# A change to a kernel

A Trainium2 kernel in raw Bass. Each change is traced through the code before it is run; then its result is given, and at the end why.

## The inputs

From the reference program:

~~~python
D_MODEL = 1024
BATCH = 1
SEQ = 256
DEPTH = 2
DEC_BATCH = 8
DEC_SEQ = 4
PAST_LEN = 2048
PAGE_SIZE = 128
N_EVEN = (DEPTH + 1) // 2
N_ODD = DEPTH // 2
CHUNK = 128
EPS = 1e-6
A_HEADS = 4
A_DK = 128
A_DV = 256
A_WIDTH = A_HEADS * A_DV
B_HEADS = 16
B_HEADDIM = 64
B_WIDTH = B_HEADS * B_HEADDIM
B_GROUPS = 2
B_STATE = 128
B_CONV = 4
B_CONV_DIM = B_WIDTH + 2 * B_GROUPS * B_STATE
C_HEADS = 8
C_DK = 128
C_DV = 256
C_WIDTH = C_HEADS * C_DV
ROPE_BASE = 10000.0
D_FF = 2816
FFN_CONV = 3
A_IN = 2 * A_HEADS * A_DK + A_WIDTH + 2 * A_HEADS + A_WIDTH
B_IN = B_WIDTH + B_CONV_DIM + B_HEADS
EVEN_IN = A_IN + B_IN
EVEN_MIX = A_WIDTH + B_WIDTH
ODD_IN = 2 * C_HEADS * C_DK + 2 * C_WIDTH
kernel_name = 'mlstm_ssd_retention_convffn_hybrid_step'
~~~

The reference program's inputs, by name, type and shape:

~~~text
x_prompt: float32 [1, 256, 1024]
x_sample: float32 [8, 4, 1024]
state_mlstm_C: float32 [1, 8, 4, 128, 256]
state_mlstm_n: float32 [1, 8, 4, 128]
state_mlstm_m: float32 [1, 8, 4]
state_ssd_conv: float32 [1, 8, 3, 1536]
state_ssd_h: float32 [1, 8, 16, 64, 128]
state_ret_S: float32 [1, 8, 8, 128, 256]
state_ffn_conv: float32 [2, 8, 2, 5632]
norm_mix_g: float32 [2, 1024]
norm_ffn_g: float32 [2, 1024]
norm_final_g: float32 [1024]
even_w_in: float32 [1, 1024, 5656]
mlstm_igate_b: float32 [1, 4]
mlstm_fgate_b: float32 [1, 4]
mlstm_norm_g: float32 [1, 1024]
ssd_conv_w: float32 [1, 4, 1536]
ssd_conv_b: float32 [1, 1536]
ssd_dt_bias: float32 [1, 16]
ssd_A_log: float32 [1, 16]
ssd_D: float32 [1, 16]
ssd_norm_g: float32 [1, 1024]
even_w_out: float32 [1, 2048, 1024]
odd_w_in: float32 [1, 1024, 6144]
ret_norm_g: float32 [1, 2048]
odd_w_out: float32 [1, 2048, 1024]
ffn_w_up: float32 [2, 1024, 5632]
ffn_conv_w: float32 [2, 3, 5632]
ffn_conv_b: float32 [2, 5632]
ffn_w_down: float32 [2, 2816, 1024]
~~~

## The kernel

This version passes the check below. Parts that the changes do not touch are left out, as marked.

~~~python
import math
from contextlib import ExitStack
import numpy as np
import concourse.bass as bass
from concourse import mybir
F32 = mybir.dt.float32
F32R = mybir.dt.float32r
ALU = mybir.AluOpType
ACT = mybir.ActivationFunctionType
P = 128
D = 1024
KD = D // P
TP, NB, TS = 256, 8, 4
NS = NB * TS
T = TP + NS
EPS = 1e-6
AH, AV = 4, 256
CH, CV = 8, 256
BH, BP, BG = 16, 64, 2
HG = BH // BG
# ... lines 21 to 28 left out
PAIRS, SI0 = BH // 2, 3
# ... lines 30 to 35 left out
BLK = 2 * P + P + NS
# ... lines 37 to 50 left out
    tiles, start, at = [], {}, 0
# ... lines 52 to 69 left out
def parts():
# ... lines 71 to 83 left out
def plan_banks():
# ... lines 85 to 149 left out
    for i in range(PAIRS):
        for h in (2 * i + 2, 2 * i + 3):
            if h < BH:
# ... lines 153 to 227 left out
CONSTS = {}
_at = 0
for _name, _w in (("ident", P), ("ones", P), ("drop", BLK), ("dist", BLK), ("own", NB * NS), ("mine", NB),
# ... lines 231 to 244 left out
for _t, _k0, _k1 in parts():
# ... lines 246 to 252 left out
def build(nc, xin, wts, consts, starts, vecs, sconv, fconv, c_in, r_in, h_in,
          y_out, c_out, cp_out, m_out, sconv_out, h_out, hp_out, r_out, rp_out, f_out):
    ctx = ExitStack()
    with ctx:
# ... lines 257 to 263 left out
            def take(self, name, shape, dt=F32):
                t = nc.alloc_sbuf_tensor_at(name, shape, dt, offset=self.at)
                self.at += (int(np.prod(shape[1:])) * 4 + 31) // 32 * 32
                assert self.at <= top, name
                return t
# ... lines 269 to 295 left out
        E = att.take("E", [P, 2, BLK])
        Sp = att.take("Sp", [P, 2, BLK])
# ... lines 298 to 314 left out
        st_a = st + [early.take(f"st{i}", [P, 4, AV + 1]) for i in (3, 4)]
        assert early.at <= conv.at
        ml = Area(att.at)
        qT = ml.take("qT", [P, AH, T])
        kT = ml.take("kT", [P, AH, T])
        vA = ml.take("vA", [P, 3, AH, AV + 1])
        y2 = Area(att.at)
        YH = y2.take("YH", [P, 8, T], F32R)
        YL = y2.take("YL", [P, 8, T], F32R)
        up = Area(y2.at)
        assert ffn.at <= up.at
        upH = up.take("upH", [P, KD, T], F32R)
        upL = up.take("upL", [P, KD, T], F32R)
        even = Area(max(ml.at, y2.at))
        xbcT = even.take("xbcT", [P, XB, T])
        zT = even.take("zT", [P, 8, T])
        cols = even.take("cols", [P, 3, 2 * P])
        adec = even.take("adec", [P, AH, NB])
        sdec = even.take("sdec", [P, NB, BH])
        nMS = even.take("nMS", [P, BLK], F32R)
        acS = even.take("acS", [P, BLK], F32R)
        identR = even.take("identR", [P, P], F32R)
        foldR = even.take("foldR", [P, NS], F32R)
        drop = nc.alloc_sbuf_tensor_at("drop", [P, BLK], F32R, offset=at_cst + 4 * CONSTS["drop"][0])
        rsm = even.take("rsm", [P, 6, 16])
        rw = Area(conv.at)
        slab = rw.take("slab", [P, 2, T])
# ... lines 342 to 349 stand in the diff
        sd = Area(keep.at)
        cm = sd.take("cm", [P, BG, NB, NS])
        bnat = sd.take("bnat", [P, 3, BG, P])
        itmp = sd.take("itmp", [P, GW])
        xws = sd.take("xws", [P, D], F32R)
        bst = sd.take("bst", [P, BG, P], F32R)
        sd.at = max(sd.at, conv.at)
        xdt = sd.take("xdt", [P, 3, D])
        assert sd.at <= at_num
        sd = Area(at_num)
        bm = sd.take("bm", [P, NB, BG, P], F32R)
        sts = [sd.take(f"sts{i}", [P, GW])[:] for i in range(SSLOTS - 4)]
        sts += [hF[:, 2 * i:2 * i + 2, :].rearrange("p a t -> p (a t)")[:, 0:GW] for i in range(4)]
        assert sd.at <= att.at
        sd = Area(at_num)
        rst2 = sd.take("rst2", [P, BG, T])
        sd = Area(att.at)
        pst = nc.alloc_sbuf_tensor_at("pst", [P, 2, GW], F32, offset=sd.at)
        E2 = sd.take("E2", [P, 4, BLK])
        cbm = sd.take("cbm", [P, BG, BLK])
        assert sd.at <= ml.at
        odd = Area(att.at)
        rqT = odd.take("rqT", [P, CH, T])
        rkT = odd.take("rkT", [P, CH, T])
        at_rvA = odd.at
        rvA = odd.take("rvA", [P, CH, 3, CV])
        st_r = st + [odd.take(f"st{i}r", [P, 4, AV + 1]) for i in (3, 4)]
# ... lines 377 to 383 left out
        def const(name):
            at, w = CONSTS[name]
            return cst[:, at:at + w]
        def v(name, i=0, p=P):
            return vec[0:p, VECS[name][0] + i:VECS[name][0] + i + 1]
        ident, ones, dist = (const(n) for n in ("ident", "ones", "dist"))
        own = const("own").rearrange("p (b l) -> p b l", b=NB)
        mine, fold, pick = const("mine"), const("fold"), const("pick")
# ... lines 392 to 395 left out
        def sem(name):
            return ctx.enter_context(nc.semaphore(name))
        resets_in, kgm_ready, cm_ready = sem("resets_in"), sem("kgm_ready"), sem("cm_ready")
        x_in = [sem(f"x_in{i}") for i in range(2)]
        const_in, table_in, vec_in = sem("const_in"), sem("table_in"), sem("vec_in")
        sst_in, fst_in = sem("sst_in"), sem("fst_in")
        raw_in = [sem(f"raw_in{i}") for i in range(RING)]
        st_in = [sem(f"st_in{i}") for i in range(SLOTS)]
        st_out = [sem(f"st_out{i}") for i in range(SLOTS)]
        sts_in = [sem(f"sts_in{i}") for i in range(SSLOTS)]
        sts_out = [sem(f"sts_out{i}") for i in range(SSLOTS)]
        pout_out = [sem(f"pout_out{i}") for i in range(2)]
        pst_out, fout_out, small_out, y_stored = (sem(n) for n in ("pst_out", "fout_out", "small_out", "y_stored"))
        act_step, dve_step, pool_step = sem("act_step"), sem("dve_step"), sem("pool_step")
        hi_ready, lo_ready, mid_read = sem("hi_ready"), sem("lo_ready"), sem("mid_read")
        gemm_done, mix_done = sem("gemm_done"), sem("mix_done")
        gemm_dve, ssq_ready, tap_done = sem("gemm_dve"), sem("ssq_ready"), sem("tap_done")
        mix_act, mix_dve = sem("mix_act"), sem("mix_dve")
        blank = sem("blank")
        x_ready, sq_ready, rstd_ready = sem("x_ready"), sem("sq_ready"), sem("rstd_ready")
        xhi_ready, xlo_ready = sem("xhi_ready"), sem("xlo_ready")
        zeroed, fill_done, tail_done, conv_done = (sem(n) for n in ("zeroed", "fill_done", "tail_done", "conv_done"))
        silu_done, hid_ready, hidhi_ready, hidlo_ready = (sem(n) for n in ("silu_done", "hid_ready", "hidhi_ready", "hidlo_ready"))
        row_dve, row_act, slab_ready = sem("row_dve"), sem("row_act"), sem("slab_ready")
        exp_ready, drop_ready, qm_ready = sem("exp_ready"), sem("drop_ready"), sem("qm_ready")
        var_ready, inv_ready, yn_ready = sem("var_ready"), sem("inv_ready"), sem("yn_ready")
        yhi_ready, ylo_ready = sem("yhi_ready"), sem("ylo_ready")
        xws_ready, e_ready, xw_ready = sem("xws_ready"), sem("e_ready"), sem("xw_ready")
        dec_ready, bm_ready = sem("dec_ready"), sem("bm_ready")
        zq_ready, sq2_ready, srs_ready, yg_ready = (sem(n) for n in ("zq_ready", "sq2_ready", "srs_ready", "yg_ready"))
        rope_ready, y_ready, si_ready = sem("rope_ready"), sem("y_ready"), sem("si_ready")
# ... lines 427 to 433 stand in the diff
        class Steps:
            def __init__(self, eng, own_sem):
                self.eng, self.own, self.count, self.last = eng, own_sem, {}, None
            def do(self, ins, s=None):
                s = self.own if s is None else s
                self.count[s.name] = self.count.get(s.name, 0) + 1
                ins.then_inc(s, 1)
                self.last = (s, self.count[s.name])
            def settle(self):
                self.eng.wait_ge(*self.last)
        def wait_tile(eng, t):
            eng.wait_ge(gemm_done, t + 1)
        def wait_tile_empty(eng, t):
            eng.wait_ge(gemm_dve, t + 1)
        def wait_job(eng, name):
            eng.wait_ge(mix_done, JOB[name] + 1)
        def wait_empty(eng, name):
            n = JOB[name]
            eng.wait_ge(mix_act if JOBS[n][1] == "act" else mix_dve, JOB_EMPTIED[n])
        def wait_read(eng, c):
            kind, n = CHUNK_READ[c]
            eng.wait_ge(gemm_done if kind == "tile" else mid_read, n)
        def smp(ap):
            return ap[:, TP:T].rearrange("p (b t) -> p b t", b=NB)
        def padded(ap, w, at=0):
            s = at + w + TP
            return ap[:, s:s + NB * (w + TS)].rearrange("p (b t) -> p b t", b=NB)
        def bc(ap, axis, n):
            a = ap.unsqueeze(axis)
            return a.broadcast_to([*a.shape[:axis], n, *a.shape[axis + 1:]])
# ... lines 464 to 485 left out
        def _(sp):
# ... lines 487 to 499 left out
            def heads(kind, count, first, w):
                for h in range(count):
# ... lines 502 to 504 left out
                    for x in range(2):
                        n = 2 * hg + x
                        wait_empty(sp, f"{kind}ss{h}.{4 * x + 3}")
                        dst, _ = state_dram(n, True)
                        sp.dma_start(dst, state(n)[:, :, 0:w]).then_inc(st_out[n % SLOTS], 16)
# ... lines 510 to 512 left out
            def heads_r():
                def store(h, x):
                    n = 2 * (AH + h) + x
                    wait_empty(sp, f"rss{h}.{4 * x + 3}")
                    dst, _ = state_dram(n, True)
                    sp.dma_start(dst, state(n)[:, :, 0:CV]).then_inc(st_out[n % SLOTS], 16)
# ... lines 519 to 539 left out
            for i in range(2):
                half = slice(i * KD // 2, (i + 1) * KD // 2)
# ... lines 542 to 549 left out
            sp.dma_start(resets[0:BH], starts).then_inc(resets_in, 16)
# ... lines 551 to 592 left out
        def _(pe):
            mm = nc.tensor.matmul
            def tiles(ts, rhs, operand=None, k0=0, k1=None):
# ... lines 596 to 600 left out
                for k in range(k0, k1):
                    if operand is not None:
                        pe.wait_ge(operand[0], operand[1] + k + 1)
                    for t in ts:
# ... lines 605 to 611 left out
                        mm(out, h, xh, start=(k == 0), stop=False)
                        mm(out, h, xl, start=False, stop=False)
                        last = mm(out, lo, xh, start=False, stop=(k == K - 1))
# ... lines 615 to 628 left out
            def claim(key):
                assert CLAIMS[turn_of[0]] == key, (key, CLAIMS[turn_of[0]])
                turn_of[0] += 1
                before = BEFORE[key]
                if before is not None:
                    (wait_empty if before in JOB else wait_tile_empty)(pe, before)
                return mb(key)
            def free_bank(name):
                return claim(name)
            def norm(n):
                out = free_bank(f"norm{n}")[:, 0:T]
                pe.wait_ge(ssq_ready, n + 1)
                mm(out, ones, hF[:, 0, :], start=True, stop=True).then_inc(mix_done, 1)
            def operand_of(n):
                return lambda k: (H[n][0][:, k, :], H[n][1][:, k, :])
            def turn(name, src):
                out = free_bank(name)
                for g, (a, n) in enumerate(((0, P), (P, P), (TP, NS))):
                    last = nc.tensor.transpose(out[0:n, g * P:(g + 1) * P], src[:, a:a + n], ident)
                last.then_inc(mix_done, 1)
            def turn_back(name, src):
                out = free_bank(name)
                for g in range(2):
                    nc.tensor.transpose(out[:, g * P:(g + 1) * P], src(g), ident)
                mm(out[:, TP:T], src(2), pick, start=True, stop=True).then_inc(mix_done, 1)
            def scores(out, k, q):
# ... lines 655 to 665 stand in the diff
                q, k = qk(h)
                if kind == "r":
                    pe.wait_ge(rope_ready, CH + h + 1)
                out = free_bank(f"{kind}sc{h}")
                scores(out, k, q).then_inc(mix_done, 1)
                turn(f"{kind}kn{h}", k)
            def middle(kind, h, hg, va, w, ahead):
                s = Sp[:, hg % 2, :]
                out = free_bank(f"{kind}oi{h}")
                pe.wait_ge(qm_ready, hg + 1)
                for b in range(NB):
                    n = 2 * hg + b // 4
                    pe.wait_ge(st_in[n % SLOTS], 16 * (n // SLOTS + 1))
                    last = mm(out[QUAD[b % 4], 0:w], qTm[:, hg % 2, b, :], state(n)[:, b % 4, 0:w],
                              start=(b < 4), stop=(b >= 4))
                last.then_inc(mix_done, 1)
                wait_empty(pe, f"{kind}sc{h}")
                out = free_bank(f"{kind}o0{h}")
                mm(out[:, 0:w], s[:, 0:P], va(0), start=True, stop=True).then_inc(mix_done, 1)
                out = free_bank(f"{kind}o1{h}")
                mm(out[:, 0:w], s[:, P:TP], va(0), start=True, stop=False)
                mm(out[:, 0:w], s[:, TP:TP + P], va(1), start=False, stop=True).then_inc(mix_done, 1)
                out = free_bank(f"{kind}sp{h}")
                wait_empty(pe, f"{kind}kn{h}")
                mm(out[:, 0:w], kg[:, hg % 2, 0, :], va(0), start=True, stop=False)
                mm(out[:, 0:w], kg[:, hg % 2, 1, :], va(1), start=False, stop=True).then_inc(mix_done, 1)
# ... lines 692 to 694 left out
                for quad in QUAD:
                    last = mm(out[quad, 0:w], s[0:NS, TP + P:BLK], va(2)[0:NS], start=True, stop=True)
                last.then_inc(mix_done, 1)
# ... lines 698 to 700 left out
                for b in range(m - 1, NB, m):
                    out = free_bank(f"{kind}ss{h}.{b}")
                    for i in range(m):
                        last = mm(out[:, i * even:(i + 1) * even], kgm[STACK, b - m + 1 + i, :], vst[STACK, 0:even],
                                  start=True, stop=True)
                    last.then_inc(mix_done, 1)
# ... lines 707 to 720 left out
                norm(n)
                for i in range(2, 2 * KF):
                    tiles([t0 + i], operand_of(n))
                for i in range(KD):
                    tiles([START[f"down{l}"] + i], lambda k: (HH[:, k, :], HL[:, k, :]),
                          (hidlo_ready, KF * l) if i == 0 else None)
            def qk_a(h):
                return qT[:, h, :], kT[:, h, :]
            def gate_columns():
                pe.wait_ge(slab_ready, 1)
                for s in range(2):
                    turn(f"col{s}", slab[:, s, :])
                out = free_bank("adec")
                for h in range(AH):
                    last = mm(out[:, h * NB:(h + 1) * NB], ident[0:AH, h:h + 1].broadcast_to([AH, P]),
                              rsm[0:AH, 2, 0:NB], start=True, stop=True)
                last.then_inc(mix_done, 1)
                out = free_bank("sdec")
                mm(out[:, 0:NB * BH], ones[0:BH, :], dg[0:BH, :, :].rearrange("p b h -> p (b h)"),
                   start=True, stop=True).then_inc(mix_done, 1)
            pe.wait_ge(blank, 1)
            for _ in range(WARM):
                mm(banks[0][:, 0:T], rstd[:, 0:P], rstd[:], start=True, stop=True)
            tiles([T0, T0 + 1], operand_of(0), (xlo_ready, 0))
            for t in range(T0 + 2, START["even_out"]):
                if t == COLS:
# ... lines 747 to 753 stand in the diff
                    row_max(2)
                tiles([t], operand_of(0))
                if t == T0 + 2:
                    pe.wait_ge(const_in, 16)
                    norm(0)
                if 9 <= t <= 16:
                    wait_tile_empty(pe, t - 1)
                    turn(f"v{t - 9}", vT[:, (t - 9) % 2, :])
            heads("a", AH, 0, qk_a, lambda g, h: vA[:, g, h, :], AV + 1)
            pe.wait_ge(silu_done, XB)
            for g in range(BG):
                out = free_bank(f"cb{g}")
                scores(out, xbcT[:, 8 + g, :], xbcT[:, 10 + g, :]).then_inc(mix_done, 1)
            for g in range(BG):
                turn(f"bn{g}", xbcT[:, 8 + g, :])
            def sbc(h):
                log_rows(f"sbc{h}", acS, h)
            sbc(0)
            sbc(1)
            for i in range(3):
                turn(f"xn{i}", xbcT[:, i, :])
            back("a", AH - 1, AH - 1)
            def sy(i):
                out = free_bank(f"sy{i}")
                pe.wait_ge(e_ready, 2 * i + 2)
                pair = [(slice(e * BP, (e + 1) * BP), slice((2 * i + e) * BP, (2 * i + e + 1) * BP), E2[:, (2 * i + e) % 4, :])
                        for e in range(2)]
                for half, x, e in pair:
                    mm(out[half, 0:TP], xdt[:, 0, x], e[:, 0:TP], start=True, stop=False)
                for half, x, e in pair:
                    mm(out[half, P:TP], xdt[:, 1, x], e[:, TP:TP + P], start=False, stop=False)
                for half, x, e in pair:
                    last = mm(out[half, TP:T], xdt[0:NS, 2, x], e[0:NS, TP + P:BLK], start=False, stop=True)
                last.then_inc(mix_done, 1)
            def si(g):
                out = free_bank(f"si{g}")
                pe.wait_ge(cm_ready, 1)
                for b in range(NB):
                    n = g * NB + b
                    pe.wait_ge(sts_in[n % SSLOTS], 16 * (n // SSLOTS + 1))
                    last = mm(out[QUAD[b % 4], :], cm[:, g, b, :], sts[n % SSLOTS], start=(b < 4), stop=(b >= 4))
                last.then_inc(mix_done, 1)
            def sx(g):
                out = free_bank(f"sx{g}")
                pe.wait_ge(si_ready, g + 1)
                for i in range(4):
                    last = mm(out[:, i * NS:(i + 1) * NS], itmp[:, i * P:(i + 1) * P], fold, start=True, stop=True)
                last.then_inc(mix_done, 1)
            def sp_(g):
                sl = slice(g * GW, (g + 1) * GW)
                out = free_bank(f"sp{g}")
                mm(out[:, :], bnat[:, 0, g, :], xdt[:, 0, sl], start=True, stop=False)
                mm(out[:, :], bnat[:, 1, g, :], xdt[:, 1, sl], start=False, stop=True).then_inc(mix_done, 1)
            def su(g, b):
                sl = slice(g * GW, (g + 1) * GW)
                out = free_bank(f"su{g}.{b}")
                mm(out[:, :], bm[STACK, b, g, :], xws[STACK, sl], start=True, stop=True).then_inc(mix_done, 1)
            for i in range(PAIRS):
                for h in (2 * i + 2, 2 * i + 3):
                    if h < BH:
# ... lines 814 to 838 left out
            for g in range(BG):
                out = free_bank(f"sn{g}")
                for i in range(4):
                    pe.wait_ge(sq2_ready, 4 * g + i + 1)
                    last = mm(out[:, 0:T], ones, xbcT[:, 4 * g + i, :], start=(i == 0), stop=(i == 3))
                last.then_inc(mix_done, 1)
# ... lines 845 to 852 left out
            def intra(h):
# ... lines 854 to 856 left out
                for b in range(NB):
                    n = 2 * hg + b // 4
                    pe.wait_ge(st_in[n % SLOTS], 16 * (n // SLOTS + 1))
                    last = mm(out[QUAD[b % 4], 0:w], qTm[:, hg % 2, b, :], state(n)[:, b % 4, 0:w],
                              start=(b < 4), stop=(b >= 4))
                last.then_inc(mix_done, 1)
# ... lines 863 to 865 left out
                mm(out[:, 0:w], Sp[:, hg % 2, 0:P], rvA[:, h, 0, :], start=True, stop=True).then_inc(mix_done, 1)
            def chunk_products(h):
                hg, w, s = AH + h, CV, Sp[:, (AH + h) % 2, :]
                out = free_bank(f"ro1{h}")
                mm(out[:, 0:w], s[:, P:TP], rvA[:, h, 0, :], start=True, stop=False)
                mm(out[:, 0:w], s[:, TP:TP + P], rvA[:, h, 1, :], start=False, stop=True).then_inc(mix_done, 1)
                out = free_bank(f"rsp{h}")
                wait_empty(pe, f"rkn{h}")
                mm(out[:, 0:w], kg[:, hg % 2, 0, :], rvA[:, h, 0, :], start=True, stop=False)
                mm(out[:, 0:w], kg[:, hg % 2, 1, :], rvA[:, h, 1, :], start=False, stop=True).then_inc(mix_done, 1)
            def sample_out(h):
                hg, w = AH + h, CV
                out = free_bank(f"ros{h}")
                for quad in QUAD:
                    last = mm(out[quad, 0:w], Sp[0:NS, hg % 2, TP + P:BLK], rvA[0:NS, h, 2, :], start=True, stop=True)
                last.then_inc(mix_done, 1)
            def updates(h, ends):
# ... lines 883 to 885 left out
                for b in ends:
                    out = free_bank(f"rss{h}.{b}")
                    for i in range(2):
                        last = mm(out[:, i * CV:(i + 1) * CV], kgm[STACK, b - 1 + i, :], vst[STACK, 0:CV],
                                  start=True, stop=True)
                    last.then_inc(mix_done, 1)
# ... lines 892 to 931 left out
        def _(eng):
# ... lines 933 to 935 left out
            def split(upto):
                while at[0] <= min(upto, CHUNKS - 1):
# ... lines 938 to 941 left out
                    s.do(act(wh[:, c % RING, :], raw[:, c % RING, :], ACT.Copy), hi_ready)
                    at[0] += 1
            def rsqrt(dst, src, n, ready):
                s.do(act(dst, src, ACT.Ln, scale=1.0 / n, bias=eps[0:dst.shape[0]]))
                s.settle()
                s.do(act(dst, dst, ACT.Exp, scale=-0.5), ready)
# ... lines 948 to 950 left out
            def high_and_square(n, i):
                if n < 4:
                    s.do(act(H[n][0][:, i, :], xT[:, i, :], ACT.Copy, scale=v(f"norm{n}", i)), xhi_ready)
# ... lines 954 to 966 left out
            def norm(n):
# ... lines 968 to 970 left out
                s.do(act(rstd[:], mb(f"norm{n}")[:, 0:T], ACT.Ln, scale=1.0 / D, bias=eps), mix_act)
                s.settle()
                s.do(act(rstd[:], rstd[:], ACT.Exp, scale=-0.5), rstd_ready)
            def first_tap(n, t, x, width, tap, bias):
                wait_tile_empty(eng, t)
                eng.wait_ge(fill_done, n + 1)
                s.do(act(cy[:, n % 4, 0:width], x[:, 0:width], ACT.Identity, scale=tap, bias=bias), tap_done)
            def y_high(n, dst, src):
                s.do(act(dst, src, ACT.Copy), yhi_ready)
            def weights(kind, h, hg):
# ... lines 981 to 983 left out
                if kind == "a":
# ... lines 985 to 988 left out
                    s.do(act(E[0:NS, sl, TP + P:BLK], b[0:NS, TP + P:BLK], ACT.Exp, bias=cols[0:NS, 2, h:h + 1]), mix_act)
                else:
                    s.do(act(E[:, sl, :], dist, ACT.Exp, scale=LOG_GAMMA[h]), exp_ready)
# ... lines 992 to 996 left out
            def keys(kind, h, hg):
                wait_job(eng, f"{kind}kn{h}")
                b = mb(f"{kind}kn{h}")
                def wk(g, n):
                    if kind == "a":
                        return cols[0:n, g, 96 + h:97 + h]
                    return const("retk")[0:n, g * CH + h:g * CH + h + 1]
                for g in range(2):
                    s.do(act(kg[:, hg % 2, g, :], b[:, g * P:(g + 1) * P], ACT.Copy, scale=wk(g, P)))
                if hg:
                    eng.wait_ge(kgm_ready, hg)
                for dst in (kst[ROW[0]], kst[ROW[2]], kgs[0:NS]):
                    s.do(act(dst, b[0:NS, TP:TP + P], ACT.Copy, scale=wk(2, NS)), mix_act if dst.dtype == F32 else kst_hi)
            def inverse(hg):
# ... lines 1011 to 1013 left out
                s.do(act(sm[:, 6, :], sm[:, 5, :], ACT.Exp, scale=-0.5), inv_ready)
            def heads(kind, count, first, Y, w, values):
# ... lines 1016 to 1018 left out
                if kind == "a":
                    s.do(act(vst[STACK, AV + 1:AV + 2], ones[STACK, 0:1], ACT.Copy, scale=0.0))
                for h in range(count):
# ... lines 1022 to 1025 left out
                    wq = cols[:, 2, 32 + h:33 + h] if kind == "a" else const("retq")[:, h:h + 1]
                    s.do(act(num[:, hg % 2, 2, 0:w], mb(f"{kind}oi{h}")[:, 0:w], ACT.Copy, scale=wq), mix_act)
                    for g in range(2):
                        wait_job(eng, f"{kind}o{g}{h}")
                        s.do(act(num[:, hg % 2, g, 0:w], mb(f"{kind}o{g}{h}")[:, 0:w], ACT.Copy), mix_act)
# ... lines 1031 to 1035 left out
                    s.do(act(pout[:, hg % 2, 0:w], mb(f"{kind}sp{h}")[:, 0:w], ACT.Copy), mix_act)
                    if h:
                        wait_job(eng, f"{kind}ss{h - 1}.{NB - 1}")
                    for row in ROW[0:2]:
                        s.do(act(vst[row, 0:w], values(h), ACT.Copy), vst_hi)
# ... lines 1041 to 1053 left out
            def ffn(l):
                t0 = START[f"up{l}"]
                split(last_chunk(t0 + 1) + 3)
                norm(2 * l + 1)
                def silu(j):
                    eng.wait_ge(conv_done, XB + 2 * KF * l + 2 * j + 1)
                    if j >= 2:
                        eng.wait_ge(hid_ready, KF * l + j - 1)
                    s.do(act(sgate[:, j % 2, 0:304], cy[:, 2 * (j % 2), 0:304], ACT.Silu), silu_done)
                def high(j):
                    eng.wait_ge(hid_ready, KF * l + j + 1)
                    s.do(act(HH[:, j, :], hidF[:, j % 3, :], ACT.Copy), hidhi_ready)
                for i in range(2 * KF + 4):
                    if i < 2 * KF:
                        split(last_chunk(t0 + i) + 3)
                    if 1 <= i <= 2 * KF:
                        m = i - 1
                        n = XB + 2 * KF * l + m
                        if m % 2 and m >= 4:
                            eng.wait_ge(hid_ready, KF * l + m // 2 - 1)
                        first_tap(n, t0 + m, pad[:, n % 4, 1:], 304, v("fcw", (2 * KF * l + m) * 3),
                                  v("fcb", 2 * KF * l + m))
                    if i % 2 and 5 <= i < 2 * KF + 5:
                        high((i - 5) // 2)
                    if i % 2 and 3 <= i < 2 * KF + 3:
                        silu((i - 3) // 2)
                out_tiles(f"down{l}", 2 * l + 2)
# ... lines 1081 to 1086 stand in the diff
                s.do(act(rsm[0:AH, 2, 0:NB], rsm[0:AH, 2, 0:NB], ACT.Exp))
                s.do(act(slab[96:96 + BH, 1, :], rows[0:BH, 2, :], ACT.Exp, scale=-1.0))
                s.do(act(slab[64:64 + BH, 1, :], ac[0:BH, :], ACT.Exp))
                s.do(act(rsm[0:BH, 3, 0:NB], smp(ac[0:BH, :])[:, :, TS - 1], ACT.Exp), row_act)
            def silu_x(i):
                eng.wait_ge(conv_done, i + 1)
                s.do(act(xbcT[:, i, 0:TP], cy[:, i % 4, 0:TP], ACT.Silu))
                s.do(act(smp(xbcT[:, i, :]), padded(cy[:, i % 4, :], W1, -W1)[:, :, W1:], ACT.Silu), silu_done)
            log_and_exp()
            eng.wait_ge(vec_in, 16)
            for i in range(KD):
                if i % (KD // 2) == 0:
                    eng.wait_ge(x_in[i // (KD // 2)], 16)
                s.do(act(hH[:, i, :], xT[:, i, :], ACT.Copy, scale=v("norm0", i)), xhi_ready)
                if i % (KD // 2) == 1:
                    split(i // (KD // 2))
            for i in range(KD):
                s.do(act(hF[:, i, :], xT[:, i, :], ACT.Square), sq_ready)
                if i == 3:
                    split(2)
            split(5)
# ... lines 1108 to 1115 stand in the diff
            def finish(t):
                kind, i = TILES[t][1:3]
                if kind in ("og", "z"):
                    wait_tile_empty(eng, t)
                if kind == "gates":
                    log_and_exp()
                    eng.wait_ge(row_dve, 1)
                    s.do(act(rows[0:AH, 3, :], rows[0:AH, 3, :], ACT.Exp))
                    s.do(act(rows[0:BH, 4, :], rows[0:BH, 4, :], ACT.Exp))
                    s.do(act(rsm[0:BH, 5, 0:1], v("alog", p=BH), ACT.Exp))
                    s.settle()
                    s.do(act(rows[0:AH, 3, :], rows[0:AH, 3, :], ACT.Ln, bias=1.0))
                    s.do(act(rows[0:BH, 4, :], rows[0:BH, 4, :], ACT.Ln, bias=1.0), row_act)
                elif kind == "og":
                    s.do(act(hF[:, i, :], hF[:, i, :], ACT.Sigmoid))
                elif kind == "z":
                    s.do(act(zT[:, i, :], zT[:, i, :], ACT.Silu))
                elif kind == "xbc":
                    first_tap(i, t, pad[:, i % 4, :], 312, v("scw", 4 * i), v("scb", i))
                    if i >= 2:
                        silu_x(i - 2)
            for t in range(T0, START["even_out"]):
                split(last_chunk(t) + 3)
                if TILES[t - 1][1:3] == ("og", 2):
                    gate_exponentials()
                if t > T0:
# ... lines 1142 to 1152 left out
            for g in range(BG):
                wait_job(eng, f"cb{g}")
                b = mb(f"cb{g}")
                s.do(act(cbm[:, g, 0:TP + P], b[:, 0:TP + P], ACT.Copy))
                s.do(act(cbm[0:NS, g, TP + P:BLK], b[0:NS, TP + P:BLK], ACT.Copy), mix_act)
# ... lines 1158 to 1160 left out
            for g in range(BG):
                wait_job(eng, f"bn{g}")
                b = mb(f"bn{g}")
                s.do(act(bnat[:, 0:2, g, :], b[:, 0:TP].rearrange("p (g n) -> p g n", g=2), ACT.Copy))
                s.do(act(bst[ROW[0], g, :], b[0:NS, TP:TP + P], ACT.Copy), bst_hi)
                s.do(act(bst[ROW[2], g, :], b[0:NS, TP:TP + P], ACT.Copy), bst_hi)
                s.do(act(bnat[0:NS, 2, g, :], b[0:NS, TP:TP + P], ACT.Copy), mix_act)
            for h in range(BH):
# ... lines 1169 to 1175 left out
                s.do(act(x[0:NS, TP + P:BLK], b[0:NS, TP + P:BLK], ACT.Exp, bias=cols[0:NS, 2, c:c + 1]), mix_act)
                if h == 1:
                    back("a", AH - 1, y_even)
                if h in (10, 11):
                    eng.wait_ge(xt_ready, 1)
                    s.do(act(xws[ROW[h - 10], :], xt[0:NS, :], ACT.Copy), xst_hi)
            for g in range(BG):
                wait_job(eng, f"sp{g}")
                s.do(act(pst[:, g, :], mb(f"sp{g}")[:, :], ACT.Copy), mix_act)
# ... lines 1185 to 1189 left out
            for g in range(BG):
                wait_job(eng, f"sn{g}")
                s.do(act(rst2[:, g, :], mb(f"sn{g}")[:, 0:T], ACT.Ln, scale=1.0 / GW, bias=eps), mix_act)
                s.settle()
                s.do(act(rst2[:, g, :], rst2[:, g, :], ACT.Exp, scale=-0.5), srs_ready)
# ... lines 1195 to 1211 left out
            def product(name, dst, scale=1.0):
                wait_job(eng, name)
                s.do(act(dst, mb(name)[:, 0:CV], ACT.Copy, scale=scale), mix_act)
# ... lines 1215 to 1221 left out
            for h in range(CH):
# ... lines 1223 to 1230 left out
                product(f"roi{h}", num[:, hg % 2, 2, 0:CV], const("retq")[:, h:h + 1])
# ... lines 1232 to 1240 left out
                for row in ROW[0:2]:
                    s.do(act(vst[row, 0:CV], rvA[0:NS, h, 2, :], ACT.Copy), vst_hi)
# ... lines 1243 to 1257 left out
        def _(eng):
# ... lines 1259 to 1261 left out
            copy = nc.vector.tensor_copy
            at = [0]
            def split(upto):
                while at[0] <= min(upto, CHUNKS - 1):
# ... lines 1266 to 1269 left out
                    do(tt(wl[:, c % RING, :], raw[:, c % RING, :], wh[:, c % RING, :].bitcast(F32), ALU.subtract), lo_ready)
                    at[0] += 1
            def low(n, i):
                eng.wait_ge(xhi_ready, KD * n + i + 1)
                hi, lo = H[n]
                do(stt(out=lo[:, i, :], in0=xT[:, i, :], scalar=v(f"norm{n}", i), in1=hi[:, i, :].bitcast(F32),
                       op0=ALU.mult, op1=ALU.subtract), xlo_ready)
            def out_tiles(phase, n):
                for i in range(KD):
# ... lines 1279 to 1283 left out
                    eng.sem_inc(x_ready, 1)
# ... lines 1285 to 1288 left out
            def scaled(t, dst):
                wait_tile(eng, t)
                do(tt(dst, mb(t)[:, 0:T], rstd[:], ALU.mult), gemm_dve)
# ... lines 1292 to 1298 left out
            def turned(name, dst):
                wait_job(eng, name)
                b = mb(name)
                do(copy(dst(slice(0, 2), P), b[:, 0:TP].rearrange("p (g n) -> p g n", g=2)))
                do(copy(dst(2, NS), b[0:NS, TP:TP + P]), mix_dve)
# ... lines 1304 to 1306 left out
            def front(kind, h, hg):
# ... lines 1308 to 1316 left out
                do(stt(out=Sp[0:NS, sl, TP + P:BLK], in0=b[0:NS, TP + P:BLK], scalar=KSCALE,
                       in1=E[0:NS, sl, TP + P:BLK], op0=ALU.mult, op1=ALU.mult), mix_dve)
# ... lines 1319 to 1331 left out
            def statistics(kind, h, hg):
# ... lines 1333 to 1351 left out
                else:
                    settle()
                    do(copy(sm[:, 4, :], mv[:, :, 1]), var_ready)
            def normalise(kind, h, hg):
# ... lines 1356 to 1359 left out
                else:
                    do(copy(sm[:, 7, :], sm[:, 6, :]))
                settle()
                for g in range(3):
                    do(ts(num[:, sl, g, 0:CV], num[:, sl, g, 0:CV], mv[:, g, 0:1], sm[:, 7, g:g + 1],
                          ALU.subtract, ALU.mult), yn_ready if g == 2 else None)
# ... lines 1366 to 1417 left out
            def gate_rows(t):
                b = mb(t)
                a4, b16 = slice(0, AH), slice(0, BH)
# ... lines 1421 to 1425 left out
                do(tt(dx, b[64:64 + BH, 0:T], rstd[b16], ALU.mult), gemm_dve)
# ... lines 1427 to 1429 left out
                do(ts(dx, dx, v("dtb", p=BH), None, ALU.add))
# ... lines 1431 to 1434 left out
                do(stt(out=lf, in0=fx, scalar=0.0, in1=f3, op0=ALU.min, op1=ALU.subtract))
# ... lines 1436 to 1439 left out
                do(copy(slab[32:32 + BH, 1, :], dt))
# ... lines 1441 to 1447 left out
                do(scan(out=ac[b16, :], data0=kp[b16], data1=rows[b16, 7, :], initial=0.0, op0=ALU.mult, op1=ALU.add))
                settle()
                do(ts(slab[b16, 1, :], ac[b16, :], -1.0, None, ALU.mult))
                a = slab[a4, 0, :]
                do(tt(a, li, cum, ALU.subtract))
                settle()
                do(copy(li, a))
# ... lines 1455 to 1464 left out
                do(copy(ends[:, 0:1], M[:, TP - 1:TP]))
                do(copy(ends[:, 1:NB + 1], smp(M)[:, :, TS - 1]))
                do(ts(nM[a4, :], M, -1.0, None, ALU.mult))
                do(tt(rows[a4, 3, :], cum, M, ALU.add))
                settle()
                do(copy(rsm[a4, 1, 0:1], rows[a4, 3, TP - 1:TP]))
                do(copy(rsm[a4, 1, 1:NB + 1], smp(rows[a4, 3, :])[:, :, TS - 1]))
                do(tt(smp(rows[a4, 4, :]), bc(m0, 2, TS), smp(M), ALU.subtract))
                do(ts(rows[a4, 5, 0:TP], a[:, 0:TP], ends[:, 0:1], None, ALU.subtract))
                do(tt(smp(rows[a4, 5, :]), smp(a), bc(ends[:, 1:NB + 1], 2, TS), ALU.subtract))
                do(tt(rsm[a4, 2, 0:NB], m0, ends[:, 1:NB + 1], ALU.subtract))
                do(ts(rows[b16, 2, 0:TP], ac[b16, 0:TP], ac[b16, TP - 1:TP], None, ALU.subtract))
                do(tt(smp(rows[b16, 2, :]), smp(ac[b16, :]), bc(smp(ac[b16, :])[:, :, TS - 1], 2, TS), ALU.subtract), row_dve)
# ... lines 1478 to 1481 left out
                do(tt(dg[b16], bc(rsm[b16, 3, 0:NB], 2, BH), bc(ident[b16, 0:BH], 1, NB), ALU.mult), slab_ready)
            def gate_columns():
                for c in range(2):
                    wait_job(eng, f"col{c}")
                    at = P + 64 if c else 32
                    wide = BH if c else AH
                    for quad in QUAD[1:]:
                        do(copy(cols[quad, 2, at:at + wide], mb(f"col{c}")[0:NS, TP + at % P:TP + at % P + wide]))
                    turned(f"col{c}", lambda g, p: cols[0:p, g, c * P:(c + 1) * P])
                wait_job(eng, "adec")
                do(copy(adec[:], mb("adec")[:, 0:AH * NB].rearrange("p (h b) -> p h b", h=AH)), mix_dve)
                wait_job(eng, "sdec")
                do(copy(sdec[:], mb("sdec")[:, 0:NB * BH].rearrange("p (b h) -> p b h", b=NB)), mix_dve)
# ... lines 1495 to 1551 left out
            def si(g):
# ... lines 1553 to 1559 left out
                eng.sem_inc(si_ready, 1)
# ... lines 1561 to 1576 left out
            for i in range(PAIRS + 1):
                for h in (2 * i, 2 * i + 1):
                    if h < BH:
                        wait_empty(eng, f"sbc{h}")
                        x, c = E2[:, h % 4, :], cbm[:, h // HG, :]
                        for part in ((slice(0, P), slice(0, TP + P)), (slice(0, NS), slice(TP + P, BLK))):
                            do(tt(x[part], x[part], c[part], ALU.mult),
                               e_ready if part[0].stop == NS else None)
# ... lines 1585 to 1591 left out
                if i == SI0 + 1:
                    settle()
                    eng.wait_ge(small_out, 32)
                    do(tt(xt[0:NS, :].rearrange("p (h e) -> p h e", h=BH), xdt[0:NS, 2, :].rearrange("p (h e) -> p h e", h=BH),
                          bc(cols[0:NS, 2, P + 96:P + 96 + BH], 2, BP), ALU.mult), xt_ready)
# ... lines 1597 to 1602 left out
            for g in range(2):
                x = xdt[:, g, :].rearrange("p (h e) -> p h e", h=BH)
                do(tt(x, x, bc(cols[:, g, P + 96:P + 96 + BH], 2, BP), ALU.mult), xw_ready if g else None)
# ... lines 1606 to 1612 left out
            for i in range(9):
# ... lines 1614 to 1619 left out
                if i:
                    eng.wait_ge(yhi_ready, 8 + i)
                    do(tt(YL[:, i - 1, :], zT[:, i - 1, :], YH[:, i - 1, :].bitcast(F32), ALU.subtract), ylo_ready)
# ... lines 1623 to 1628 left out
            cos, sin = const("cos"), const("sin")
# ... lines 1630 to 1710 left out
        def _(eng):
            s = Steps(eng, pool_step)
            do, settle = s.do, s.settle
            tt, copy = nc.gpsimd.tensor_tensor, nc.gpsimd.tensor_copy
# ... lines 1715 to 1732 left out
            def fill(n, x, kept, w):
                if n >= 4:
                    eng.wait_ge(conv_done, n - 3)
                do(copy(padded(x, w)[:, :, 0:w], kept), fill_done)
            def keep_rows(n, x, dst, w, t):
                wait_tile_empty(eng, t)
                do(copy(dst[:, 0:w], x[:, TP:TP + w]))
                do(copy(dst[:, w:(NB + 1) * w].rearrange("p (b r) -> p b r", b=NB), padded(x, w)[:, :, TS:TS + w]), tail_done)
# ... lines 1741 to 1747 left out
            def back(kind, h, y):
                for i in range(2):
# ... lines 1750 to 1752 left out
                    do(tt(lo, yF[:, n % 2, :], hi.bitcast(F32), ALU.subtract), ylo_ready)
            def split_keys(kind, h, hg):
# ... lines 1755 to 1757 left out
                do(tt(kst[ROW[1]], kgs[0:NS], kst[ROW[0]].bitcast(F32), ALU.subtract), klo_ready)
# ... lines 1759 to 1761 left out
                do(tt(kgm[STACK], bc(kst[STACK].bitcast(F32), 1, NB), bc(mine[STACK], 2, P), ALU.mult), kgm_ready)
            def heads(kind, count, first, q, Y, w, values):
                if first:
                    queries(kind, 0, first, q(0))
                for h in range(count):
# ... lines 1767 to 1771 left out
                    do(tt(vst[ROW[2], 0:w], values(h), vst[ROW[0], 0:w].bitcast(F32), ALU.subtract), vst_ready)
# ... lines 1773 to 1779 left out
            def ffn(l):
                def hidden(p):
                    sl = p % 2
                    eng.wait_ge(silu_done, XB + KF * l + p + 1)
                    eng.wait_ge(conv_done, XB + 2 * KF * l + 2 * p + 2)
                    if p >= 3:
                        eng.wait_ge(hidlo_ready, KF * l + p - 2)
                    g, u, o = sgate[:, sl, :], cy[:, 2 * sl + 1, :], hidF[:, p % 3, :]
                    do(tt(o[:, 0:TP], g[:, 0:TP], u[:, 0:TP], ALU.mult))
                    do(tt(smp(o), padded(g, W2, -W2)[:, :, W2:], padded(u, W2, -W2)[:, :, W2:],
                          ALU.mult), hid_ready)
                def low(p):
                    eng.wait_ge(hidhi_ready, KF * l + p + 1)
                    do(tt(HL[:, p, :], hidF[:, p % 3, :], HH[:, p, :].bitcast(F32), ALU.subtract), hidlo_ready)
                for i in range(2 * KF + 3):
                    n = XB + 2 * KF * l + i
                    if i < 2 * KF:
                        if l == 1 and i == 0:
                            eng.wait_ge(fout_out, 16)
                        fill(n, pad[:, n % 4, 1:], fst[:, l, i, :, :], W2)
                    if i >= 3:
                        m = i - 3
                        keep_rows(n - 3, pad[:, (n - 3) % 4, 1:], fout[:, m, :], W2, START[f"up{l}"] + m)
                    if i % 2 and i >= 5:
                        hidden((i - 5) // 2)
                    if i % 2 and i >= 7:
                        low((i - 7) // 2)
                hidden(KF - 1)
                for p in range(KF - 2, KF):
# ... lines 1809 to 1834 stand in the diff
            for i in range(XB + 3):
                if i == 4:
                    wait_empty(eng, "sdec")
                    zero_attention()
                    queries("a", 0, 0, qT[:, 0, :])
                    split_keys("a", 0, 0)
                if i < XB:
                    fill(i, pad[:, i % 4, :], sst[:, i], W1)
                if i >= 3:
                    keep_rows(i - 3, pad[:, (i - 3) % 4, :], sout[:, i - 3, :], W1, XBC0 + i - 3)
            eng.wait_ge(slab_ready, 1)
            eng.dma_start(m_out, rsm[0:AH, 1, 0:NB + 1]).then_inc(small_out, 16)
            eng.wait_ge(tail_done, XB)
            eng.dma_start(sconv_out, sout[:]).then_inc(small_out, 16)
            heads("a", AH, 0, lambda h: qT[:, h, :], y_even, AV + 1, lambda h: vA[0:NS, 2, h, :])
            settle()
            for i in (3, 4):
                eng.wait_ge(st_out[i], 16)
            for g in range(BG):
                do(tt(cm[:, g], bc(xbcT[:, 10 + g, TP:T], 1, NB), own, ALU.mult), cm_ready if g else None)
            for i in range(2):
                eng.wait_ge(pout_out[i], 16 * (AH // 2))
            for g in range(BG):
                wait_empty(eng, f"bn{g}")
                settle()
                do(tt(bst[ROW[1], g, :], bnat[0:NS, 2, g, :], bst[ROW[0], g, :].bitcast(F32), ALU.subtract))
                settle()
                do(tt(bm[STACK, :, g, :], bc(bst[STACK, g, :].bitcast(F32), 1, NB), bc(mine[STACK], 2, P), ALU.mult), bm_ready)
            eng.wait_ge(xst_hi, 1)
            settle()
            do(tt(xws[ROW[2], :], xt[0:NS, :], xws[ROW[0], :].bitcast(F32), ALU.subtract), xws_ready)
# ... lines 1866 to 1899 left out
def constants():
    c = np.zeros((P, CONST_W), np.float32)
    def put(name, a):
        at, w = CONSTS[name]
# ... lines 1904 to 1908 left out
    gap = np.full((P, BLK), -1.0)
    gap[:, 0:TP] = query - key
    gap[:, TP:TP + P] = query[:, :P] - key
    same = ns[:, None] // TS == ns[None, :] // TS
    gap[:NS, TP + P:] = np.where(same, ns[None, :] - ns[:, None], -1)
    put("drop", np.where(gap >= 0, 0, -1e30))
    put("dist", np.where(gap >= 0, gap, 1e9))
    put("own", np.broadcast_to(np.arange(NB)[:, None] == ns[None, :] // TS, (P, NB, NS)))
# ... lines 1917 to 1933 left out
def starts():
# ... lines 1935 to 1937 left out
    drop = -1e30 * first
    drop[0] = 0
    return np.broadcast_to(np.stack([1 - first, drop]).astype(np.float32), (BH, 2, T))
def kernel(**inputs):
# ... lines 1942 to 1963 left out
    gates[:, 64:64 + BH] = w[:, 5640:5656]
# ... lines 1965 to 1972 left out
        at, n = VECS[name]
# ... lines 1974 to 1994 left out
    h_in = a["state_ssd_h"][0].reshape(NB, BH * BP, P).transpose(0, 2, 1)
# ... lines 1996 to 2016 left out
    h = r["h_out"].transpose(0, 2, 1).reshape(NB, BH, BP, P)
    hp = r["hp_out"].T.reshape(1, BH, BP, P)
# ... lines 2019 to 2024 left out
~~~

## The check

Each version is built for the chip and then run in the instruction-level simulator with its race detector on. The run must end, and the outputs must be finite and agree with the reference within bounds. A version can fail by a data race, a semaphore race, a deadlock, NaN or inf, wrong values, a read of memory that it has not written, or a refusal by the build. The simulator fills memory that was never written with NaN and refuses most reads of bytes that still belong to an earlier tile.

## Change 1, to the kernel above

~~~diff
--- before.py
+++ after.py
@@ -342,8 +342,6 @@
         rows = rw.take("rows", [P, 9, T])
         nM = rw.take("nM", [P, T])
         ac = rw.take("ac", [P, T])
-        rest = rw.take("rest", [P, T])
-        part = rw.take("part", [P, T], F32R)
         dg = rw.take("dg", [P, NB, BH])
         resets = rw.take("resets", [P, 2, T])
         assert rw.at <= at_pout
@@ -427,7 +425,9 @@
         ROW = [slice(i * NS, (i + 1) * NS) for i in range(3)]
         QUAD = [slice(i * NS, (i + 1) * NS) for i in range(4)]
         STACK = slice(0, 3 * NS)
-        rows_zero, parts_ready = sem("rows_zero"), sem("parts_ready")
+        rows_hi, parts_ready = sem("rows_hi"), sem("parts_ready")
+        PARTS = slice(0, 2 * NS)
+        PIECES = ((slice(0, TP), slice(0, TP)), (slice(TP, BLK), slice(P, T)))
         kst_hi, klo_ready = sem("kst_hi"), sem("klo_ready")
         vst_hi, vst_ready = sem("vst_hi"), sem("vst_ready")
         xt_ready, xst_hi, bst_hi = sem("xt_ready"), sem("xst_hi"), sem("bst_hi")
@@ -655,11 +655,11 @@
                 mm(out[:, 0:TP], k[:, 0:P], q[:, 0:TP], start=True, stop=True)
                 mm(out[:, TP:TP + P], k[:, P:TP], q[:, P:TP], start=True, stop=True)
                 return mm(out[0:NS, TP + P:BLK], k[:, TP:T], q[:, TP:T], start=True, stop=True)
-            def log_rows(name, parts3, h):
+            def log_rows(name, parts, h):
                 out = free_bank(name)
-                one = foldR[STACK, h:h + 1].broadcast_to([3 * NS, P])
+                one = foldR[PARTS, h:h + 1].broadcast_to([2 * NS, P])
                 mm(out[:, 0:BLK], identR[:], drop[:], start=True, stop=False)
-                mm(out[:, 0:BLK], one, parts3[STACK], start=False, stop=True).then_inc(mix_done, 1)
+                mm(out[:, 0:BLK], one, parts[PARTS], start=False, stop=True).then_inc(mix_done, 1)
             def row_max(h):
                 log_rows(f"abc{h}", nMS, h)
             def front(kind, h, qk):
@@ -747,7 +747,7 @@
                     gate_columns()
                 if t == FRONT:
                     pe.wait_ge(drop_ready, 1)
-                    pe.wait_ge(parts_ready, 2)
+                    pe.wait_ge(parts_ready, 4)
                     row_max(0)
                     row_max(1)
                     front("a", 0, qk_a)
@@ -1081,6 +1081,9 @@
             def gate_exponentials():
                 log_and_exp()
                 eng.wait_ge(row_dve, 2)
+                for x, dst, n in ((nM, nMS, AH), (ac, acS, BH)):
+                    for to, of in PIECES:
+                        s.do(act(dst[0:n, to], x[0:n, of], ACT.Copy), rows_hi)
                 s.do(act(slab[64:64 + AH, 0, :], rows[0:AH, 3, :], ACT.Exp, scale=-1.0))
                 s.do(act(slab[32:32 + AH, 0, TP:T], rows[0:AH, 4, TP:T], ACT.Exp))
                 s.do(act(rows[0:AH, 5, :], rows[0:AH, 5, :], ACT.Exp))
@@ -1108,8 +1111,7 @@
             norm(0)
             eng.wait_ge(table_in, 16)
             for dst in (nMS, acS):
-                s.do(act(dst[:], const("drop"), ACT.Copy, scale=0.0), rows_zero)
-            s.settle()
+                s.do(act(dst[:], const("drop"), ACT.Copy, scale=0.0))
             s.do(act(drop[:], const("drop"), ACT.Copy))
             s.do(act(foldR[:], fold, ACT.Copy))
             s.do(act(identR[:], ident, ACT.Copy), drop_ready)
@@ -1809,26 +1811,11 @@
                     low(p)
                 eng.wait_ge(tail_done, XB + 2 * KF * (l + 1))
                 eng.dma_start(f_out[l], fout[:]).then_inc(fout_out, 16)
-            def three_parts(x, dst, n):
-                r, p = rest[0:n], part[0:n]
-                pieces = ((slice(0, TP), slice(0, TP)), (slice(TP, BLK), slice(P, T)))
-                do(copy(p, x[0:n]))
-                settle()
-                for to, of in pieces:
-                    do(copy(dst[0:n, to], p[:, of]))
-                do(tt(r, x[0:n], p.bitcast(F32), ALU.subtract))
-                settle()
-                do(copy(p, r))
-                settle()
-                for to, of in pieces:
-                    do(copy(dst[NS:NS + n, to], p[:, of]))
-                    do(tt(dst[2 * NS:2 * NS + n, to], r[:, of], p[:, of].bitcast(F32), ALU.subtract))
-                settle()
-                eng.sem_inc(parts_ready, 1)
-            eng.wait_ge(slab_ready, 1)
-            eng.wait_ge(rows_zero, 2)
-            three_parts(nM, nMS, AH)
-            three_parts(ac, acS, BH)
+            eng.wait_ge(rows_hi, 4)
+            for x, dst, n in ((nM, nMS, AH), (ac, acS, BH)):
+                for to, of in PIECES:
+                    do(tt(dst[NS:NS + n, to], x[0:n, of], dst[0:n, to].bitcast(F32), ALU.subtract), parts_ready)
+            settle()
             eng.wait_ge(sst_in, 16)
             eng.wait_ge(fst_in, 16)
             eng.wait_ge(table_in, 16)
~~~

### Trace

1. The hunks, in order.
   - Hunk 1 drops tiles `rest` and `part`, so `dg` and `resets` move down in area `rw`.
   - Hunk 2 swaps semaphore `rows_zero` for `rows_hi` and adds `PARTS` (64 partitions) and `PIECES`.
   - Hunk 3: `log_rows` contracts over 64 partitions of `foldR` and `nMS`/`acS`, not 96.
   - Hunk 4: PE waits for `parts_ready` 4, not 2.
   - Hunk 5: ACT writes the high parts of `nMS`, `acS`, four increments of `rows_hi`.
   - Hunk 6: the zero fills count on `act_step`, and a `settle` goes away.
   - Hunk 7: Pool loses `three_parts` and the waits `slab_ready` 1 and `rows_zero` 2. It waits for `rows_hi` 4 and writes the low parts.

2. Space. `slab` is 2304 bytes, `rows` 10368, `nM` and `ac` 1152 each: 14976. `dg` (512 bytes) moves from offset 17280 to 14976, and `resets` (2304 bytes) from 17792 to 15488. The area shrinks by 2304 bytes and ends at 17792, so `assert rw.at <= at_pout` holds more easily. Does the new address collide in time? The bytes stay inside `rw`. `resets` is filled early by SP and used by the gate scans. `dg` is read by the `sdec` matmul. If `num` overlies them, its first printed writers are the ACT copies of `aoi0`; PE issues that job after `sdec`, and it waits for `qm_ready`, which Pool raises after `wait_empty(eng, "sdec")`. The later users come behind the reads. Early users of the old `rest`/`part` bytes, if any, are in left-out lines.

3. Shapes of `PIECES`. `BLK` = 256+128+32 = 416 and `T` = 288. Piece one: columns 0:256 from 0:256. Piece two: 256:416 (160) from 128:288 (160). Both match, and together they cover all 416 columns, as the old `pieces` did.

4. Does a 64-row contraction meet unwritten or stale rows? The fills write `dst[:]`, all 128 partitions and 416 columns, as a finite `drop` value times 0.0, giving zero or minus zero. For `nMS`, rows 0:4 then hold high parts and 32:36 low parts; rows 4:32 and 36:64 stay zero. For `acS`, rows 0:16 and 32:48 are filled. `foldR[PARTS, h:h+1]` picks row h of each 32-row group: h = 0 gives 0 and 32; h = 15 gives 15 and 47. Both operands start at partition 0. The output is 416 fp32, 1664 bytes, within one 2 KiB bank. The flags of the two matmuls are unchanged.

5. Is the zero fill ordered before the overwrites? On ACT, the fills count on `act_step` among the first, and `finish` for the gates tile runs `s.settle()` after the `alog` exponential, a later `act_step` count. That finish precedes `gate_exponentials`, since DVE needs its `row_act` before the second `row_dve`. The fills have therefore completed when hunk 5 writes. Pool overwrites rows 32 and up only after `rows_hi` 4, which ACT raises later still. Removing the `rows_zero` wait costs nothing.

6. The removed `settle` also stood between two reads of `const("drop")` and `act(drop[:], const("drop"), ACT.Copy)`, which rewrites the same bytes. Can the rewrite overtake the reads? Both sides are on ACT, which the Trainium skill's ScalarE and PSUM pages put among the strict FIFO queues, though that order alone is no wait for the reads' completion. The later instruction reads each element before it writes it. An early rounded value would also still give zero when scaled by 0.0. The neighbours `foldR` and `identR` touch other bytes.

7. ACT's new reads. `nM` is written by `do(ts(nM[a4, :], M, -1.0, ...))`, followed by `settle()` before the final `row_dve`; `ac` comes from the scan, also followed by `settle()`. `eng.wait_ge(row_dve, 2)` stands directly ahead of the four copies, so their inputs are complete. No printed DVE line rewrites `nM` or `ac` afterwards.

8. Pool. `rows_hi` has exactly four increments: `nM` piece 0, piece 1, `ac` piece 0, piece 1. At 4 all high parts have landed. The reads of `x` inherit DVE's completion through ACT's wait, so the dropped `slab_ready` is not needed for them. Output starts at partition 32 and both inputs at 0; the replaced code wrote partition 64 from 0, so the form is one this engine carries. Four distinct output regions with no dependence among them, all written from partition 32 with all inputs read from 0, need no settle in between. The closing `settle()` waits for `parts_ready` 4, Pool's own last increment, attached to the instruction.

9. Does dropping `slab_ready` expose later Pool work? `fill(0..3)` writes `pad` columns after `sst_in`, `fst_in` and `table_in`. `zero_attention` and the queries come after `sdec` has been emptied, later than `slab_ready`; `m_out` keeps its own `wait_ge(slab_ready, 1)`. Between `row_dve` 2 and `slab_ready` DVE works on gate rows and `dg`; the four lines left out there are not judged.

10. PE. `parts_ready` reaches 4 after all low parts, and these follow the high parts, so PE's wait covers both engines. Deadlock check: PE waits for Pool, Pool for ACT, ACT for DVE's `row_dve` 2, and DVE for the gates tile and ACT's first `row_act`. Nothing in that chain waits for `parts_ready`, and Pool now starts earlier than before.

11. Precision. Three terms become two: high rounded to F32R, and the remainder rounded to F32R. The remainder is exact in fp32 before its own rounding. The weights and activations of every projection use the same high-plus-low form. The rows are cumulative logs used in an exponent, so an absolute error matters. With sums of tens or hundreds and a two-term error near fp32's own, the factor moves by roughly 1e-5 to 1e-4. The Trainium skill does not say F32R's mantissa width, so a little doubt stays. `nM` carries no -1e30 of consequence, since the mask enters through `drop` separately.

12. Weighing. The riskiest new access is Pool's read of `nM` and `ac` without `slab_ready`; `eng.wait_ge(row_dve, 2)` before the `rows_hi` copies closes it. The removed settle changes no value, since an early rounded value would still give zero when scaled by 0.0, and the precision loss looks tolerable. The forecast is that the version passes.

Verdict before the run: it passes the check (chance of passing: 83 in 100).

### Result

The version passed the check. It also gave the right result on a Trainium2 chip.

## Why change 1 passed

A near version failed with a data race:

~~~text
RaceCondition: Serialization hazard (Pool instruction with Q7 core 0 writing SBUF partitions 32-47 then Pool instruction with Q7 core 2 writing SBUF partitions 32-47): the earlier instruction is Pool instruction #22 and engine Pool is only synchronized with Pool instructions through #16 when the current instruction issues; two Q7 cores both reading, or both writing, the same 16 SBUF partitions at the same time can corrupt data and hang the Pool engine (seen on trn2 hardware). Make the Pool engine wait for the earlier instruction's completion before it issues the current one.
Earlier instruction:
[cut]
~~~

From that version to this one:

~~~diff
--- before.py
+++ after.py
@@ -1816,4 +1816,5 @@
                 for to, of in PIECES:
                     do(tt(dst[NS:NS + n, to], x[0:n, of], dst[0:n, to].bitcast(F32), ALU.subtract), parts_ready)
+            settle()
             eng.wait_ge(sst_in, 16)
             eng.wait_ge(fst_in, 16)
~~~

The place that could most easily break is the handover on Pool from the new low-part loop to the convolution fills. The four `tt(dst[NS:NS + n, to], ...)` start at partition 32, so Q7 core 0 writes inside partitions 32-47. The next printed Pool compute instruction is `fill(0, ...)`, a copy with no partition slice. If, as its unsliced operands suggest, it covers all 128 partitions, core 2 serves 32-47 there.

The closing `settle()` waits for the last increment made through `Steps`, which is `parts_ready` 4. Only these four instructions increment that semaphore, so at 4 all of them have finished before a fill issues.

The near version lacks just this line. Its message names core 0, then core 2, both writing 32-47, with Pool synchronized only through #16 when #22 is the earlier instruction. #22 is likely one of the four subtractions and the later one likely a fill; the message is cut. The waits on `sst_in`, `fst_in` and `table_in` cover DMAs, not Pool.

The deciding rule comes from the message: two Q7 cores must not both write, or both read, the same 16 partitions at once. The GPSIMD page adds that consecutive Pool instructions are no barrier between cores. In the earlier passing kernel, `three_parts` had its own `settle()` after its last compute instruction, ahead of `eng.sem_inc(parts_ready, 1)`.

The trace in hindsight. The forecast was right. Step 8 found the deciding line, `settle()`, but gave no reason for it; step 9 passed the following fills without comparing cores. Step 6 is false in its source: "the Trainium skill's ScalarE and PSUM pages"; the strict FIFO statement stands on the PSUM and TensorE pages, while the ScalarE page says back-to-back ACTIVATEs overlap by about 93 ns. Step 12 is false in "The riskiest new access is Pool's read of `nM` and `ac`"; the near version shows it is the change of Q7 cores over partitions 32-47. Steps 5 and 10 rested partly on left-out DVE waits, step 2 on left-out early users, step 11 on a guess about F32R. The pass settles the precision doubt within the check's bounds.

To carry over. When a change adds or moves Pool instructions that start at a partition other than 0, check whether any earlier or later Pool instruction makes a different Q7 core also write, or also read, the same 16 partitions, and which wait on Pool's own completion, or explicit drain, stands between them.
